# A change to a kernel

A Trainium2 kernel in Tile. Each change is traced through the code before it is run; then its result is given, and at the end why.

## The inputs

From the reference program:

~~~python
D_MODEL = 2048
BATCH = 1
SEQ = 256
DEPTH = 1
CHUNK = 64
Q_BLOCK = 128
ROPE_THETA = 10000.0
NORM_EPS = 1e-6
N_HEADS = 16
N_KV_HEADS = 4
HEAD_DIM = 128
ATTN_WIDTH = N_HEADS * HEAD_DIM
KV_WIDTH = N_KV_HEADS * HEAD_DIM
TOPK_MAX = 256
N_IDX_HEADS = 16
IDX_DIM = 64
SSM_EXPAND = 2
SSM_WIDTH = SSM_EXPAND * D_MODEL
SSM_HEAD_DIM = 64
SSM_HEADS = SSM_WIDTH // SSM_HEAD_DIM
SSM_GROUPS = 8
SSM_STATE = 128
CONV_WIDTH = 4
CONV_CH = SSM_WIDTH + 2 * SSM_GROUPS * SSM_STATE
D_FF = -(-8 * D_MODEL // (3 * 256)) * 256
IN_SIZES = (ATTN_WIDTH, KV_WIDTH, KV_WIDTH, N_IDX_HEADS * IDX_DIM, IDX_DIM, N_IDX_HEADS, SSM_WIDTH, CONV_CH, SSM_HEADS)
IN_COLS = sum(IN_SIZES)
kernel_name = 'hybrid_dsa_ssd_block'
_drawn_inputs = setup_inputs
def setup_inputs(seed: int = 0) -> dict:
    key = jax.random.key(seed)
    ks = jax.random.split(key, 20)
    f32 = jnp.float32
    L = DEPTH
    def nrm(k, shape, fan_in):
        return jax.random.normal(k, shape, f32) * (fan_in ** -0.5)
    def gain(k, shape):
        return 1.0 + 0.02 * jax.random.normal(k, shape, f32)
    dt0 = jnp.exp(jax.random.uniform(ks[8], (L, SSM_HEADS), f32, minval=math.log(1e-3), maxval=math.log(1e-1)))
    return {
        'x': jax.random.normal(ks[0], (BATCH, SEQ, D_MODEL), f32),
        'w_in': nrm(ks[1], (L, D_MODEL, IN_COLS), D_MODEL),
        'w_gate': nrm(ks[2], (L, D_MODEL, 2 * D_MODEL), D_MODEL),
        'w_attn_branch': nrm(ks[3], (L, ATTN_WIDTH, D_MODEL), ATTN_WIDTH),
        'w_ssm_branch': nrm(ks[4], (L, SSM_WIDTH, D_MODEL), SSM_WIDTH),
        'w_out': nrm(ks[5], (L, D_MODEL, D_MODEL), D_MODEL),
        'conv_w': nrm(ks[6], (L, CONV_WIDTH, CONV_CH), CONV_WIDTH),
        'conv_b': 0.02 * jax.random.normal(ks[7], (L, CONV_CH), f32),
        'dt_bias': dt0 + jnp.log(-jnp.expm1(-dt0)),
        'a_log': jnp.log(jax.random.uniform(ks[9], (L, SSM_HEADS), f32, minval=1.0, maxval=16.0)),
        'd_skip': 1.0 + 0.1 * jax.random.normal(ks[10], (L, SSM_HEADS), f32),
        'g_ssm_norm': gain(ks[11], (L, SSM_WIDTH)),
        'g_mix': gain(ks[12], (L, D_MODEL)),
        'g_ffn': gain(ks[13], (L, D_MODEL)),
        'w_ffn_in': nrm(ks[14], (L, D_MODEL, 2 * D_FF), D_MODEL),
        'w_ffn_out': nrm(ks[15], (L, D_FF, D_MODEL), D_FF),
        'g_final': gain(ks[16], (D_MODEL,)),
    }
def setup_inputs(seed=0):
    import zlib
    import numpy as np
    out = dict(_drawn_inputs(seed))
    spreads = {}
    factors = {'conv_b': 3.793, 'g_ssm_norm': 5.338, 'g_ffn': 4.174, 'g_final': 2.904}
    for name, (base, spread) in spreads.items():
        noise = np.random.default_rng([zlib.crc32(name.encode()), seed]).standard_normal(out[name].shape)
        drawn = base * np.exp(spread * noise) if base else spread * noise
        out[name] = __import__('jax').numpy.asarray(drawn.astype(out[name].dtype))
    for name, factor in factors.items():
        out[name] = (out[name] * factor).astype(out[name].dtype)
    return out
~~~

## The kernel

This version passes the check below. Parts that the changes do not touch are left out, as marked.

~~~python
import math
from contextlib import ExitStack, nullcontext
import concourse.bass as bass
import concourse.tile as tile
from concourse import mybir
from concourse._compat import with_exitstack
F32 = mybir.dt.float32
F32R = mybir.dt.float32r
AF = mybir.ActivationFunctionType
ALU = mybir.AluOpType
AX = mybir.AxisListType
P = 128
S = 256
T = S // P
D = 2048
KT = D // P
# ... lines 17 to 23 left out
GROUPS = 8
SH = 64
HPG = SH // GROUPS
DFF = 5632
NPAIR = DFF // 512
EPS = 1e-6
NEG_VIS = -3.0e38
NEG_SEL = -3.4028e38
NEG_BIAS = -1.0e30
# ... lines 33 to 39 stand in the diff
C_CB = 208
C_GF = 256
C_GS = 272
# ... lines 43 to 59 stand in the diff
    whi = ctx.enter_context(tc.tile_pool(name="whi", bufs=4))
# ... lines 61 to 74 stand in the diff
        uid[0] += 1
        return f"{s}_{uid[0]}"
    def big_t(shape, dt=F32, name="b"):
        return big.tile(shape, dt, tag="s8", name=nm(name))
    def mid_t(shape, dt=F32, name="m"):
        return mid.tile(shape, dt, tag="s4", name=nm(name))
    def ev_t(shape, name):
        return ev.tile(shape, F32, tag="ev", name=nm(name))
    def tr_t(shape, name="tr"):
        return trp.tile(shape, F32, tag="tr", name=nm(name))
    def sd_t(shape, name="sd"):
        return trp.tile(shape, F32, tag="tr", name=nm(name))
    jobs = []
    def advance(job):
        try:
            job[0] += next(job[1])
        except StopIteration:
            jobs.remove(job)
    def job_of(steps):
        job = [0, steps]
        jobs.append(job)
        advance(job)
        return job
    def tick(n):
        for job in list(jobs):
            job[0] -= n
            while job[0] <= 0 and job in jobs:
                advance(job)
    def finish(job):
        while job in jobs:
            advance(job)
    PRE = 3000
    hi_ops = []
    xt_sb = [big_t([P, 8, S], name="xt") for _ in range(2)]
    def load_xt(k0, k1):
        i = k0 // 8
        nc.sync.dma_start(xt_sb[i][:, k0 % 8 : k0 % 8 + k1 - k0, :], xt[:, k0:k1, :])
    kc = cp.tile([P, K_T], F32, name="kc")
    tabs = mid_t([P, K_N - K_T], name="tabs")
# ... lines 114 to 120 stand in the diff
    def ccol(base, i):
        return colp[:, base + i : base + i + 1]
    def rstd_of(ssq, n, name, eng=nc.gpsimd):
        w = ssq.shape[1]
        v = sm.tile([P, w], F32, tag="rv", name=nm("rv"))
        eng.tensor_scalar(v, ssq, 1.0 / n, EPS, ALU.mult, ALU.add)
        r = sm.tile([P, w], F32, tag=name, name=nm(name))
        nc.gpsimd.tensor_tensor(r, v, neg_half[:, :w], ALU.pow)
        q = sm.tile([P, w], F32, tag="rq", name=nm("rq"))
        eng.tensor_tensor(q, r, r, ALU.mult)
        if eng is nc.vector:
            eng.scalar_tensor_tensor(q, q, -0.5, v, ALU.mult, ALU.mult)
            eng.scalar_tensor_tensor(r, q, 1.5, r, ALU.add, ALU.mult)
        else:
            eng.tensor_tensor(q, q, v, ALU.mult)
            eng.tensor_scalar(q, q, -0.5, 1.5, ALU.mult, ALU.add)
            eng.tensor_tensor(r, r, q, ALU.mult)
        return r
    xtra = []
    turn = [0]
    def hl_tiles():
        turn[0] += 1
        if xtra and turn[0] % 5 == 0:
            return xtra[0].tile([P, 1024], F32R, tag="hi", name=nm("hi")), xtra[0].tile([P, 1024], F32R, tag="lo", name=nm("lo"))
        return whi.tile([P, 1024], F32R, tag="hi", name=nm("hi")), wlo.tile([P, 1024], F32R, tag="lo", name=nm("lo"))
    def gemm(w, first, widths, nk, lhs, before=None, late=0):
        W, two = sum(widths), len(widths) == 2
        per = 1 if two else 2
        cuts = [(sum(widths[:i]), n) for i, n in enumerate(widths)]
        ps = [[], []]
# ... lines 151 to 157 stand in the diff
            a, z = kt == 0, kt == nk - 1
            for x, b, start, stop in ((lh, rh, a, False), (lh, rl, False, False), (ll, rh, False, z)):
                for i in range(len(cuts)):
                    nc.tensor.matmul(ps[t][i], x, b[i], start=start, stop=stop)
            tick(3 * len(cuts))
        kt, nc_ = 0, nk // (2 * per)
        for c in range(nc_):
            if before is not None:
                before(c)
            with tc.high_priority(PRE):
                raw = wraw.tile([P, 4, 512], F32, tag="raw", name=nm("raw"))
                rawf = raw.rearrange("p k n -> p (k n)")
                if before is None or c > 0:
                    nc.sync.dma_start(rawf[:, : 2 * per * W], w[first + c])
                else:
                    for q in range(2):
                        first_load = nc.sync.dma_start(rawf[:, q * W : (q + 1) * W], w[first][:, q * W : (q + 1) * W])
# ... lines 175 to 180 left out
            for h in range(2):
                src = rawf[:, per * h * W : per * (h + 1) * W]
                with tc.high_priority(PRE):
                    if nk - late <= kt < nk - 8:
                        hi, lo = mid_t([P, 1024], F32R, name="hi"), mid_t([P, 1024], F32R, name="lo")
                    else:
                        hi, lo = hl_tiles()
# ... lines 188 to 207 left out
    def split(dst_hi, dst_lo, src, g=None):
        if g is None:
            nc.scalar.activation(dst_hi, src, AF.Copy)
            nc.vector.tensor_tensor(dst_lo, src, dst_hi.bitcast(F32), ALU.subtract)
        else:
            nc.scalar.activation(dst_hi, src, AF.Copy, scale=g)
            nc.vector.scalar_tensor_tensor(dst_lo, src, g, dst_hi.bitcast(F32), ALU.mult, ALU.subtract)
    def trans_split(src, dst_hi, dst_lo):
        for h in range(2):
            tp = tr_t([P, 2, S])
# ... lines 218 to 224 left out
    ua = [big_t([P, 2, 8, P], F32R, name="ua") for _ in range(4)]
    def xt_of(k):
        return xt_sb[k // 8][:, k % 8, :]
    def u_chunk(c, part=0):
# ... lines 229 to 232 left out
        with tc.high_priority(PRE):
# ... lines 234 to 236 left out
            for k in range(*ks):
                q, j = divmod(k, 4)
                hi, lo = (ua[q][:, i, 2 * j : 2 * j + 2, :].rearrange("p t n -> p (t n)") for i in range(2))
# ... lines 240 to 270 left out
    def rope_apply(dst, src, t, nh, half):
        cb, sb = (0, 128) if half == 64 else (256, 320)
        ct = rope[:, cb + t * half : cb + (t + 1) * half].unsqueeze(1)
        st = rope[:, sb + t * half : sb + (t + 1) * half].unsqueeze(1)
        tmp = smx.tile([P, 512], F32, tag="rtmp", name=nm("rtmp"))
        n = nh * 2 * half
        tv = tmp[:, :n].rearrange("p (h two d) -> p h two d", two=2, d=half)
        sv = src.rearrange("p (h two d) -> p h two d", two=2, d=half)
        dv = dst.rearrange("p (h two d) -> p h two d", two=2, d=half)
        sb_ = st.broadcast_to([P, nh, half])
        nc.vector.tensor_tensor(
            dst.rearrange("p (a d) -> p a d", d=half), src.rearrange("p (a d) -> p a d", d=half),
            ct.broadcast_to([P, 2 * nh, half]), ALU.mult,
        )
        nc.vector.tensor_tensor(tv[:, :, 0, :], sv[:, :, 1, :], sb_, ALU.mult)
        nc.vector.tensor_tensor(tv[:, :, 1, :], sv[:, :, 0, :], sb_, ALU.mult)
        nc.vector.tensor_tensor(dv[:, :, 0, :], dv[:, :, 0, :], tv[:, :, 0, :], ALU.subtract)
# ... lines 288 to 294 stand in the diff
    inits = [tabs[:, K_V0 - K_T : K_V0 - K_T + P], tabs[:, K_V1 - K_T : K_V1 - K_T + S]]
    seen = [False] * T
    def index_pairs(tok, npair, h0):
        for pr in range(npair):
            tq = tr_t([P, S])
            for t in range(T):
                nc.tensor.transpose(tq[:, t * P : (t + 1) * P], tok[:, t, pr * P : (pr + 1) * P], ident)
            tmp = mid_t([P, 2, S], F32R, name="qtmp")
            qh, ql = tmp[:, 0, :], tmp[:, 1, :]
            split(qh, ql, tq)
# ... lines 305 to 320 left out
    def head_steps():
        xsq = [big_t([P, 8, S], name="xsq") for _ in range(2)]
        part = smx.tile([P, 2, S], F32, tag="rtmp", name="part")
# ... lines 324 to 347 left out
        dl, e1, rest = wk0[:SH, 384:640], wk0[:SH, 640:896], wk0[:SH, 896:1024]
        r1, r2, ones, ea = wk1[:SH, 0:256], wk1[:SH, 256:512], wk1[:SH, 512:640], wk1[:SH, 640:641]
# ... lines 350 to 357 left out
        tp = tr_t([P, S])
        for t in range(T):
            nc.tensor.transpose(tp[:SH, t * P : (t + 1) * P], dtok[:, t, :], ident)
        nc.scalar.activation(dl, tp[:SH, :], AF.Identity, bias=headp[:, 0:1])
        nc.scalar.activation(e1, dl, AF.Abs)
        nc.scalar.activation(e1, e1, AF.Exp, scale=-1.0)
        nc.scalar.activation(ea, headp[:, 1:2], AF.Exp)
        nc.vector.tensor_scalar_add(r1, e1, 2.0)
        nc.vector.reciprocal(r1, r1)
        nc.vector.tensor_tensor(r1, r1, e1, ALU.mult)
        nc.vector.tensor_tensor(r2, r1, r1, ALU.mult)
        nc.vector.tensor_scalar(e1, r2, 1.0 / 17, None, ALU.mult)
        for d in (15, 13, 11, 9, 7, 5, 3):
            nc.vector.scalar_tensor_tensor(e1, e1, 1.0 / d, r2, ALU.add, ALU.mult)
        nc.vector.scalar_tensor_tensor(e1, e1, 1.0, r1, ALU.add, ALU.mult)
        nc.vector.tensor_scalar(e1, e1, 2.0, None, ALU.mult)
        nc.vector.scalar_tensor_tensor(r1, dl, 0.0, e1, ALU.max, ALU.add)
        nc.vector.tensor_scalar(r2, r1, ea, -1.0, ALU.mult, ALU.mult)
        nc.vector.memset(ones, 1.0)
        for t in range(T):
# ... lines 378 to 384 stand in the diff
        for t in range(T):
            nc.tensor.transpose(tp[:, t * P : (t + 1) * P], kdup[:, t, :], ident)
        nc.vector.tensor_copy(kbd[0:64, 0, :], tp[0:64, :])
        nc.vector.tensor_copy(kbd[64:128, 1, :], tp[64:128, :])
        split(kbd_h, kbd_l, kbd)
        yield 24
        yield from index_pairs(qi_a, 2, 12)
        yield 48
        tp = tr_t([P, 5, SH])
        for i, src in enumerate((r1[:, 0:P], r1[:, P:S], r2[:, 0:P], r2[:, P:S], rest)):
            nc.tensor.transpose(tp[:, i, :], src, ident[:SH, :SH])
        nc.vector.tensor_copy(dcols, tp)
    def scaled(v):
        for t in range(T):
            nc.scalar.activation(v[t], v[t], AF.Copy, scale=rs(t))
        return v
    def conv_steps(xk, cb, dst):
        for h in range(2):
            tp = tr_t([P, 2, S])
            for c in range(2):
# ... lines 405 to 419 stand in the diff
    def convs(v, cb, dst):
        for n in range(2):
            scaled(v[n])
        yield 24
        for n in range(2):
            yield from conv_steps(v[n], cb + n, dst[:, 4 * n : 4 * n + 4, :])
            yield 24
    def halves(raw, cuts):
        out = {}
        for i, n in cuts:
            hi, lo = (v[:, : n * 512] for v in hl_tiles())
            src = raw[:, i : i + n, :].rearrange("p k n -> p (k n)")
            hi_ops.append(nc.scalar.activation(hi, src, AF.Copy))
            nc.vector.tensor_tensor(lo, src, hi.bitcast(F32), ALU.subtract)
            for j in range(n):
                out[i + j] = hi[:, j * 512 : (j + 1) * 512], lo[:, j * 512 : (j + 1) * 512]
        return out
    nts = [0]
    def fetch(w, i, seven):
        with tc.high_priority(PRE):
            raw = wraw.tile([P, 4, 512], F32, tag="raw", name=nm("raw"))
            nc.sync.dma_start(raw.rearrange("p k n -> p (k n)"), w[i])
            if not seven:
                return halves(raw, ((0, 2), (2, 2)))
            b = halves(raw, ((0, 2),))
            nts[0] += 1
            ta = mid_t([P, 2, 512], name="ta")
            tb = xtra[0].tile([P, 2, 512], F32, tag="tb", name=nm("tb")) if xtra and nts[0] % 2 else mid_t([P, 2, 512], name="tb")
            nc.vector.tensor_tensor(ta, raw[:, 2:4, :], raw[:, 1:3, :], ALU.subtract)
            nc.vector.tensor_tensor(tb[:, 0, :], raw[:, 3, :], ta[:, 0, :], ALU.subtract)
            b["last"] = nc.vector.tensor_tensor(tb[:, 1, :], raw[:, 0, :], tb[:, 0, :], ALU.subtract)
            for base, t in ((6, tb), (4, ta)):
                for j, v in halves(t, ((0, 2),)).items():
# ... lines 453 to 459 stand in the diff
        left.update({i: 3 * (n7 + n1) for i in (2, 3, 4, 5)})
        if after is not None:
            left[5], left[8] = 3 * n7, 3 * n1
        ps = {}
        def prods(a, *uses):
            ah, al = a
            begun = set()
            for i, b in uses:
                if i not in ps:
                    if i == 8:
                        finish(after)
                    ps[i] = tr_t([P, 512], "p8") if i == 8 else mm.tile([P, 512], F32, tag="mm", name=nm(f"p{i}"))
                    begun.add(i)
            for x, part in ((ah, 0), (ah, 1), (al, 0)):
                for i, b in uses:
                    left[i] -= 1
# ... lines 476 to 485 stand in the diff
                b = ahead
            else:
                b = fetch(w, first + 2 * q + part, seven)
            if seven:
                prods(get(q, 0), (1, b[1]))
                prods(get(q, 2), (2, b[0]))
                prods(get(q, 9), (6, b[6]))
                prods(get(q, 3), (4, b[7]))
                prods(get(q, 1), (7, b[5]))
                prods(get(q, 8), (5, b[4]))
                prods(get(q, 12), (3, b[3]))
                continue
            k0 = 4 if quads[q] else 4 * part
            d0 = 10 if quads[q] else 8 + 2 * part
            for k in range(2):
                a1, a2 = get(q, k0 + 2 * k), get(q, k0 + 2 * k + 1)
                b0, b1 = b[2 * k], b[2 * k + 1]
                if after is not None:
                    prods(a1, (2, b0), (3, b1))
                    prods(a2, (4, b0), (8, b1))
                else:
                    prods(a1, (2, b0))
# ... lines 508 to 572 stand in the diff
            for t in range(T):
                rope_apply(qi[:, b, t, :], ps[b][t], t, 6, 32)
        yield 36
        for b in range(2):
            yield from index_pairs(qi[:, b], 3, 6 * b)
        for t in range(T):
            for r in range(TOPK // 8):
                m8 = sm.tile([P, 8], F32, tag="m8", name=nm("m8"))
                nc.vector.max(m8, isc[t])
                nc.vector.match_replace(isc[t], m8, isc[t], NEG_SEL)
            nc.vector.tensor_scalar(isc[t], isc[t], -3.2e38, NEG_BIAS, ALU.is_gt, ALU.mult)
    ps_i = gemm(w_i, 0, (384, 384), KT, lhs_u)
    finish(operands)
    index = job_of(index_steps(ps_i))
    for a, f in swaps:
        split(a[:, 0, 1, :], a[:, 1, 1, :], f)
    bT = big_t([P, 8, S], name="bT")
# ... lines 590 to 618 stand in the diff
        xs = mid_t([P, 4, S], name="xsc")
        yield from conv_steps(xk, g, xs)
        yield 40
        xdt = mid_t([P, T, 512], name="xdt")
        hs = slice(g * HPG, (g + 1) * HPG)
        for t in range(T):
            tp = tr_t([P, 512])
            for c in range(4):
                nc.tensor.transpose(tp[:, c * P : (c + 1) * P], xs[:, c, t * P : (t + 1) * P], ident)
            nc.vector.tensor_tensor(
                xdt[:, t, :].rearrange("p (h d) -> p h d", d=64), tp.rearrange("p (h d) -> p h d", d=64),
                dcols[:, t, hs].unsqueeze(2).broadcast_to([P, HPG, 64]), ALU.mult,
            )
# ... lines 632 to 648 stand in the diff
            for m in range(2):
                for k, lo, n in ((0, 0, S), (1, S, P)):
                    for c in range(2):
                        hh = 2 * m + c
                        h = 4 * q + hh
                        nc.tensor.matmul(
                            yp[64 * c : 64 * c + 64, m, k * P :], xdt[:, k, h * 64 : (h + 1) * 64], E[:, hh, lo : lo + n],
                            start=(k == 0), stop=(k == 1),
                        )
            for m in range(2):
                k = 2 * q + m
                nc.vector.scalar_tensor_tensor(
                    xs[:, k, :], xs[:, k, :], ccol(C_DS, 4 * g + k), yp[:, m, :], ALU.mult, ALU.add
                )
        yield 18
        yh = mid_t([P, 4, S], F32R, name="yh")
        yl = mid_t([P, 4, S], F32R, name="yl")
        for h in range(2):
            tp = tr_t([P, 2, S])
# ... lines 668 to 680 left out
        part = smx.tile([P, 512], F32, tag="rtmp", name=nm("ysq"))[:, :S]
# ... lines 682 to 686 left out
        sq = sm.tile([P, T], F32, tag="ssq", name=nm("ssq"))
        nc.vector.tensor_copy(sq, sqp)
        res.extend((rstd_of(sq, 512, "rsg"), yh, yl))
    def ssm_out(g, job, res):
        finish(job)
        r, yh, yl = res
        for nb in range(0, 4, 2):
            ps = gemm(w_sb, 4 * g + nb, (512, 512), 4, lambda k, t: (yh[:, k, t * P : (t + 1) * P], yl[:, k, t * P : (t + 1) * P]))
            for t in range(T):
                for n in range(2):
                    a = acc[t][:, (nb + n) * 512 : (nb + n + 1) * 512]
                    if g == 0:
                        nc.scalar.activation(a, ps[n][t], AF.Copy, scale=r[:, t : t + 1])
                    else:
                        nc.vector.scalar_tensor_tensor(a, ps[n][t], r[:, t : t + 1], a, ALU.mult, ALU.add)
    pend = None
    for g in range(GROUPS):
# ... lines 704 to 710 stand in the diff
    finish(index)
    def heads_T(tok, dst):
        for h in range(2):
            tp = tr_t([P, 2, S])
            for c in range(2):
                for t in range(T):
                    o = (2 * h + c) * P
                    nc.tensor.transpose(tp[:, c, t * P : (t + 1) * P], tok[:, t, o : o + P], ident)
            nc.scalar.activation(dst[:, 2 * h : 2 * h + 2, :], tp, AF.Copy)
            yield 9
    vh = big_t([P, 2, T, 512], F32R, name="vh")
    kTt = mid_t([P, 4, S], name="kT")
    def key_steps(k, v):
        kt_ = mid_t([P, T, 512], name="ktok")
        for t in range(T):
            rope_apply(kt_[:, t, :], k[t], t, 4, 64)
            split(vh[:, 0, t, :], vh[:, 1, t, :], v[t], rs(t))
        yield 48
# ... lines 729 to 735 stand in the diff
    ya_lo = [big_t([P, 8, S], F32R, name="yal") for _ in range(2)]
    def attn_steps(j, q, sg):
        qt = mid_t([P, T, 512], name="qtok")
        for t in range(T):
            rope_apply(qt[:, t, :], q[t], t, 4, 64)
            nc.scalar.activation(sg[t], sg[t], AF.Sigmoid, scale=rs(t))
            a = acc[t][:, j * 512 : (j + 1) * 512]
            nc.vector.tensor_tensor(a, a, sg[t], ALU.mult)
        yield 30
        qT = mid_t([P, 4, S], name="qT")
        yield from heads_T(qt, qT)
        scs = []
        for t in range(T):
            n = P * (t + 1)
            sc = mid_t([P, 4, S], name="sc")
            scs.append(sc)
# ... lines 752 to 774 left out
        for t in range(T):
            pTs = []
            for s in range(t + 1):
                tp = tr_t([P, 512])
                for h in range(4):
                    nc.tensor.transpose(tp[:, h * P : (h + 1) * P], scs[t][:, h, s * P : (s + 1) * P], ident)
                pT = mid_t([P, 2, 512], F32R, name="pT")
                split(pT[:, 0, :], pT[:, 1, :], tp)
                pTs.append(pT)
                yield 12
            av = sd_t([P, 4, P], name="av")
            avf = av.rearrange("p h q -> p (h q)")
            jd = slice(j * HD, (j + 1) * HD)
            for s, pT in enumerate(pTs):
                nc.tensor.matmul(avf, vh[:, 0, s, jd], pT[:, 0, :], start=(s == 0), stop=False)
                nc.tensor.matmul(avf, vh[:, 0, s, jd], pT[:, 1, :], start=False, stop=False)
                nc.tensor.matmul(avf, vh[:, 1, s, jd], pT[:, 0, :], start=False, stop=(s == t))
            i, o = divmod(4 * j, 8)
            split(ya_hi[i][:, o : o + 4, t * P : (t + 1) * P], ya_lo[i][:, o : o + 4, t * P : (t + 1) * P], av)
            yield 12
    attn = None
    for j in range(NKV):
# ... lines 797 to 809 stand in the diff
    smx_ctx.close()
    xtra.append(ctx.enter_context(tc.tile_pool(name="xtra", bufs=1, reuse_waits="tile")))
    lhs_ya = lhs_of(ya_hi, ya_lo)
    mT, made = [], []
    def merge_steps(nb, ps):
        m = [big_t([P, 2, 4, S], F32R, name="mT") for _ in range(2)]
        mT.extend(m)
        for t in range(T):
            for n in range(2):
                sg = sga[nb + n]
                a = acc[t][:, (nb + n) * 512 : (nb + n + 1) * 512]
                nc.vector.tensor_tensor(sg[t], ps[n][t], sg[t], ALU.mult)
                nc.vector.tensor_tensor(a, a, sg[t], ALU.add)
        yield 36
        for n in range(2):
            yield from trans_split(lambda t, c: acc[t][:, (nb + n) * 512 + c : (nb + n) * 512 + c + P], m[n][:, 0], m[n][:, 1])
            yield 12
    for nb in range(0, 4, 2):
        made.append(job_of(merge_steps(nb, gemm(w_ab, 4 * nb, (512, 512), KT, lhs_ya))))
    def quad_steps(q, ops):
        f = big_t([P, 16, P], name="opf")
        for h in range(2):
            tp = tr_t([P, 2, S])
# ... lines 833 to 843 left out
        sub = lambda o, a, b: nc.vector.tensor_tensor(o, a, b, ALU.subtract)
        pairs = f[:, 0:8, :].rearrange("p (k t) n -> p k t n", t=T)
# ... lines 846 to 859 left out
        def get(i):
# ... lines 861 to 874 left out
    def out_steps(nb, ps, xr, behind, wait):
# ... lines 876 to 885 left out
    for nb in range(0, 4, 2):
        xr = [ev_t([P, T, 512], "xr") for _ in range(2)]
        for n in range(2):
            for t in range(T):
                nc.gpsimd.dma_start(xr[n][:, t, :], x[t * P : (t + 1) * P, (nb + n) * 512 : (nb + n + 1) * 512])
        ps = gemm(w_o, 4 * nb, (512, 512), KT, lhs_m)
        if nb == 2:
            ahead = fetch(w_f1, 0, QUADS[0])
        quads_made = job_of(out_steps(nb, ps, xr, ahead["last"] if nb == 2 else None, 24 if nb == 2 else 36))
        if nb == 0:
            first_made = quads_made
    finish(first_made)
    ssq2 = sm.tile([P, T], F32, tag="ssq", name="ssq_h")
    nc.vector.tensor_reduce(ssq2, sq4, AX.X, ALU.add)
    rstd2 = cp.tile([P, T], F32, name="rstd2")
    nc.vector.tensor_copy(rstd2, rstd_of(ssq2, D, "rs0"))
    def op_of(q, i):
# ... lines 903 to 908 stand in the diff
        f = xtra[0].tile([P, 7, P], F32, tag="f", name=nm("actf")) if seven else None
        for h in range(2):
            yield waits[h]
            tp = tr_t([P, 2, S])
            for c in range(2):
                for t in range(T):
                    o = (2 * h + c) * P
                    nc.tensor.transpose(tp[:, c, t * P : (t + 1) * P], src(t, o), ident)
            tv = tp.rearrange("p c (t n) -> p (c t) n", t=T)
            if seven and h == 0:
                nc.scalar.activation(f[:, 0:4, :], tv, AF.Copy)
# ... lines 920 to 924 left out
                split(a[:, 0, 0:4, :], a[:, 1, 0:4, :], f[:, 0:4, :])
# ... lines 926 to 929 left out
        def get(i):
# ... lines 931 to 937 left out
    def pair(p, seven, ext, waits):
        ps = block7(w_f1, 8 * p, QUADS, op_of, ahead if p == 0 else None)
        xa, xb = ev_t([P, T, 512], "xa"), ev_t([P, T, 512], "xb")
        x1, x2, x3, x4 = xa[:, 0, :], xa[:, 1, :], xb[:, 0, :], xb[:, 1, :]
        r0, r1 = rstd2[:, 0:1], rstd2[:, 1:2]
        add = lambda o, i, b: nc.vector.tensor_tensor(o, ps[i], b, ALU.add)
# ... lines 944 to 957 left out
        return job_of(act_steps(lambda t, o: (x2, x3)[t][:, o : o + P], seven, ext, waits, made)), made
    def act_of(act, i):
        job, made = act
        finish(job)
        return made[0](i)
    def down7(first, quads, acts, after):
        for b in range(2):
            ps = block7(w_f2, first + 2 * len(quads) * b, quads, lambda q, i: act_of(acts[q], i), None, after)
            xa, xb = ev_t([P, T, 512], "xa"), ev_t([P, T, 512], "xb")
            x1, x2, x3, x4 = xa[:, 0, :], xa[:, 1, :], xb[:, 0, :], xb[:, 1, :]
# ... lines 968 to 985 left out
    first = 0
    for p0, p1, quads in PAIR_GROUPS:
# ... lines 988 to 992 left out
        for p in range(p0, p1):
            i = p - p0
            seven = quads is not None and quads[i]
# ... lines 996 to 1011 left out
        for nb in (0, 2, 3):
            last, two = nb == 3, nb == 0
            ps = gemm(w_f2, first, (512, 512) if two else (512,), 4 * (p1 - p0), lhs_a, late=12 if last else 0)
# ... lines 1015 to 1029 left out
        for nb in range(4):
# ... lines 1031 to 1036 left out
def _layout(inp):
    import numpy as np
    def f(name):
        return np.asarray(inp[name])
    def pack(w, cols, k0=0, k1=None):
        b = w[k0:k1, cols[0] : cols[1]]
        n = cols[1] - cols[0]
        c = b.shape[0] // 512
        return b.reshape(c, 4, 128, n).transpose(0, 2, 1, 3).reshape(c, 128, 4 * n)
    x = f("x")[0]
    w_in = f("w_in")[0]
    wg, wab, wsb, wo = f("w_gate")[0], f("w_attn_branch")[0], f("w_ssm_branch")[0], f("w_out")[0]
    wf1, wf2 = f("w_ffn_in")[0], f("w_ffn_out")[0]
    a = {}
    a["xt"] = np.ascontiguousarray(x.reshape(S, KT, P).transpose(2, 1, 0))
    a["x"] = np.ascontiguousarray(x)
# ... lines 1053 to 1059 stand in the diff
        for base, tab in ((cb, np.cos(ang)), (sb, np.sin(ang))):
            cst[:, base : base + dim] = tab.reshape(T, P, dim // 2).transpose(1, 0, 2).reshape(P, dim)
    qpos = np.arange(P)
    for t, base in ((0, K_V0), (1, K_V1)):
        lim = ((qpos + t * P) // 64 + 1) * 64
# ... lines 1065 to 1070 stand in the diff
        np.repeat(f("d_skip")[0], 64).reshape(32, P).T], axis=1))
    a["heads"] = np.ascontiguousarray(np.stack([f("dt_bias")[0], f("a_log")[0]], axis=1))
    a["gfin"] = np.ascontiguousarray(f("g_final"))
    def pack2(n0, n1):
        b = np.concatenate([n0, n1], axis=1)
        n = b.shape[1]
        return b.reshape(-1, 2, 128, n).transpose(0, 2, 1, 3).reshape(-1, 128, 2 * n)
    def blocks(w, k0=0, k1=None):
        return np.concatenate([pack2(w[k0:k1, s : s + 512], w[k0:k1, s + 512 : s + 1024]) for s in range(0, D, 1024)])
    def pack7(n0, n1, quads):
        t = []
        for q, seven in enumerate(quads):
            r = [(n0[k * 128 : (k + 1) * 128], n1[k * 128 : (k + 1) * 128]) for k in range(4 * q, 4 * q + 4)]
            t.append(np.concatenate([r[1][0], r[0][0], r[0][1], r[1][1]] if seven else [*r[0], *r[1]], axis=1))
            t.append(np.concatenate([*r[2], *r[3]], axis=1))
        return np.stack(t)
# ... lines 1087 to 1090 left out
    pairs = [(u_cols(12368), u_cols(12880)), (u_cols(13392), u_cols(13904))]
# ... lines 1092 to 1103 left out
        for p0, p1, quads in PAIR_GROUPS if quads is not None for b in range(0, D, 1024)
# ... lines 1105 to 1107 left out
def kernel(**inputs):
# ... lines 1109 to 1115 left out
    for name, a in _layout(inputs).items():
        arrays[f"in_{name}_dram"] = a
        args.append(nc.dram_tensor(f"in_{name}_dram", a.shape, _mybir.dt.from_np(a.dtype), kind="ExternalInput").ap())
    args.append(nc.dram_tensor("out_0_dram", (S, D), _mybir.dt.float32, kind="ExternalOutput").ap())
# ... lines 1120 to 1123 left out
~~~

## The check

Each version is built for the chip and then run in the instruction-level simulator with its race detector on. The run must end, and the outputs must be finite and agree with the reference within bounds. A version can fail by a data race, a semaphore race, a deadlock, NaN or inf, wrong values, a read of memory that it has not written, or a refusal by the build. The simulator fills memory that was never written with NaN and refuses most reads of bytes that still belong to an earlier tile. Tile gives a tile its slot at its first write; tiles of one tag take their slots in the order in which the code first writes them, while other ready work may be reordered; a deadlock over slots is found when the kernel is built. The race detector takes semaphore waits and drains, with what follows from them, as order. Queue order serves between TensorE's matmuls and transposes, except in the row-tile case below; on another engine it does not order a compute instruction's write after an earlier compute instruction's read, whatever the distance. It also counts as data races, when nothing orders them, two engines on one PSUM bank and 32-partition quadrant, reads included; two matmuls from different row tiles of one tiling mode into one bank and quadrant; and two Pool instructions in which different Q7 cores both read or both write the same 16 partitions, the cores being counted from each operand's start partition. A wait on an engine's compute instruction covers its earlier compute instructions. Most reads of SBUF or PSUM bytes last written under another tensor's name are refused, padding included.

## Change 1, to the kernel above

~~~diff
--- before.py
+++ after.py
@@ -33,7 +33,7 @@
 PAIR_GROUPS = ((0, 4, (1, 1, 1, 0)), (4, 8, (1, 1, 1, 0)), (8, 11, None))
 QUADS = (1, 1, 1, 0)
 MIX = (1, 1, 0, 0)
-ORDER = ((3, 0), (3, 1), (0, 0), (0, 1), (1, 0), (1, 1), (2, 0), (2, 1))
+ORDER = ((2, 0), (2, 1), (0, 0), (1, 0), (0, 1), (1, 1), (3, 0), (3, 1))
 N7 = sum(MIX)
 C_GM = 0
 C_CW = 16
@@ -43,17 +43,16 @@
 C_DS = 304
 C_N = 336
 K_ID = 0
-K_TRI = 128
-K_T = 256
-K_CA = 256
-K_SA = 384
-K_CI = 512
-K_SI = 576
-K_V0 = 640
-K_V1 = 768
-K_N = 1024
+K_T = 128
+K_CA = 128
+K_SA = 256
+K_CI = 384
+K_SI = 448
+K_V0 = 512
+K_V1 = 640
+K_N = 896
 @with_exitstack
-def hybrid_block(ctx, tc, xt, x, consts, cols, heads, gfin, w_a, w_i, w_m, w_g, w_ab, w_sb, w_o, w_f1, w_f2, out):
+def hybrid_block(ctx, tc, xt, x, consts, mask, cols, heads, gfin, w_a, w_i, w_m, w_g, w_ab, w_sb, w_o, w_f1, w_f2, out):
     nc = tc.nc
     cp = ctx.enter_context(tc.tile_pool(name="cp", bufs=1))
     wraw = ctx.enter_context(tc.tile_pool(name="wraw", bufs=3))
@@ -61,14 +60,15 @@
     wlo = ctx.enter_context(tc.tile_pool(name="wlo", bufs=4))
     big = ctx.enter_context(tc.tile_pool(name="big", bufs=11))
     mid = ctx.enter_context(tc.tile_pool(name="mid", bufs=8))
-    ev = ctx.enter_context(tc.tile_pool(name="ev", bufs=2))
+    ev = ctx.enter_context(tc.tile_pool(name="ev", bufs=4))
     sm = ctx.enter_context(tc.tile_pool(name="sm", bufs=2))
     smx_ctx = ctx.enter_context(ExitStack())
     smx = smx_ctx.enter_context(tc.tile_pool(name="smx", bufs=2))
     dp = ctx.enter_context(tc.tile_pool(name="dp", bufs=1, space=bass.MemoryType.DRAM))
     uop = smx_ctx.enter_context(tc.tile_pool(name="uop", bufs=1))
-    mm = ctx.enter_context(tc.tile_pool(name="mm", bufs=7, space=bass.MemoryType.PSUM, reuse_waits="tile"))
-    trp = ctx.enter_context(tc.tile_pool(name="trp", bufs=1, space=bass.MemoryType.PSUM, reuse_waits="tile"))
+    pctx = ctx.enter_context(ExitStack())
+    mm = pctx.enter_context(tc.tile_pool(name="mm", bufs=4, space=bass.MemoryType.PSUM))
+    trp = pctx.enter_context(tc.tile_pool(name="trp", bufs=4, space=bass.MemoryType.PSUM))
     ctx.enter_context(tc.manual_schedule(engines={mybir.EngineType.PE}))
     uid = [0]
     def nm(s):
@@ -114,7 +114,6 @@
     colp = cp.tile([P, C_N], F32, name="colp")
     headp = cp.tile([SH, 2], F32, name="headp")
     ident = kc[:, K_ID : K_ID + P]
-    tri = kc[:, K_TRI : K_TRI + P]
     neg_half = cp.tile([P, T], F32, name="neg_half")
     nc.gpsimd.memset(neg_half, -0.5)
     nc.scalar.activation(cp.tile([P, T], F32, name="early"), neg_half, AF.Copy)
@@ -151,7 +150,7 @@
         held = []
         def one(t, kt, hi, lo, o):
             if not ps[t]:
-                ps[t] = [mm.tile([P, 512], F32, tag="mm", name=nm("mm"))[:, :n] for n in widths]
+                ps[t] = [(mm.tile([P, 512], F32, tag="mm", name=nm("mm")) if two else tr_t([P, 512], "mm"))[:, :n] for n in widths]
             lh, ll = lhs(kt, t)
             rh = [hi[:, o + c : o + c + n] for c, n in cuts]
             rl = [lo[:, o + c : o + c + n] for c, n in cuts]
@@ -288,7 +287,7 @@
         nc.vector.tensor_tensor(dv[:, :, 1, :], dv[:, :, 1, :], tv[:, :, 1, :], ALU.add)
     widx = smx.tile([P, T, NIDX], F32, tag="widx", bufs=1, name="widx")
     dcols = cp.tile([P, 5, SH], F32, name="dcols")
-    acum_d = dp.tile([SH, S], F32, name="acum_d")
+    acum_d = dp.tile([SH, 384], F32, name="acum_d")
     kbd_h = mid_t([P, 2, S], F32R, name="kbdh")
     kbd_l = mid_t([P, 2, S], F32R, name="kbdl")
     isc = [cp.tile([P, P * (t + 1)], F32, name=f"isc{t}") for t in range(T)]
@@ -378,7 +377,8 @@
             nc.vector.tensor_tensor_scan(dl[:, t * P : (t + 1) * P], ones, r2[:, t * P : (t + 1) * P], 0.0, ALU.mult, ALU.add)
         nc.vector.tensor_scalar(rest, dl[:, 0:P], -1.0, dl[:, P - 1 : P], ALU.mult, ALU.add)
         nc.vector.tensor_scalar(r2, dl, -1.0, None, ALU.mult)
-        nc.gpsimd.dma_start(acum_d, dl)
+        nc.gpsimd.dma_start(acum_d[:, 0:S], dl)
+        nc.gpsimd.dma_start(acum_d[:, S:384], dl[:, P:S])
         kbd = mid_t([P, 2, S], name="kbd")
         nc.gpsimd.memset(kbd, 0.0)
         tp = tr_t([P, S])
@@ -405,15 +405,16 @@
                 for t in range(T):
                     o = (2 * h + c) * P
                     nc.tensor.transpose(tp[:, c, t * P : (t + 1) * P], xk[t][:, o : o + P], ident)
-            for c in range(2):
-                ch = cb * 4 + 2 * h + c
-                a = dst[:, 2 * h + c, :]
-                nc.scalar.activation(a, tp[:, c, :], AF.Identity, scale=ccol(C_CW, 3 * 48 + ch), bias=ccol(C_CB, ch))
+            k = 2 * h
+            with tc.high_priority(2 * PRE):
+                for c in range(2):
+                    ch = cb * 4 + k + c
+                    nc.scalar.activation(dst[:, k + c, :], tp[:, c, :], AF.Identity, scale=ccol(C_CW, 3 * 48 + ch), bias=ccol(C_CB, ch))
                 for j in (2, 1, 0):
                     d = 3 - j
-                    nc.vector.scalar_tensor_tensor(
-                        a[:, d:], tp[:, c, : S - d], ccol(C_CW, j * 48 + ch), a[:, d:], ALU.mult, ALU.add
-                    )
+                    for c in range(2):
+                        a = dst[:, k + c, d:]
+                        nc.vector.scalar_tensor_tensor(a, tp[:, c, : S - d], ccol(C_CW, j * 48 + cb * 4 + k + c), a, ALU.mult, ALU.add)
             if h == 0:
                 yield 24
         nc.scalar.activation(dst, dst, AF.Silu)
@@ -453,7 +454,7 @@
                     b[base + j] = v
             b.update(halves(raw, ((3, 1),)))
             return b
-    def block7(w, first, quads, get, ahead=None, after=None, order=None):
+    def block7(w, first, quads, get, ahead=None, after=None):
         n7 = sum(quads)
         n1 = 4 * len(quads) - 2 * n7
         left = {i: 3 * n7 for i in (1, 6, 7)}
@@ -476,10 +477,9 @@
                     nc.tensor.matmul(ps[i], x, b[part], start=i in begun, stop=left[i] == 0)
                     begun.discard(i)
             tick(3 * len(uses))
-        if order is None:
-            order = [(q, part) for q in range(len(quads)) for part in range(2)]
-            if after is not None:
-                order[1:3] = order[2:0:-1]
+        order = [(q, part) for q in range(len(quads)) for part in range(2)]
+        if after is not None:
+            order[1:3] = order[2:0:-1]
         for q, part in order:
             seven = quads[q] and part == 0
             if q == part == 0 and ahead is not None:
@@ -508,65 +508,82 @@
                     prods(a2, (4, b0), (5, b1))
                     prods(get(q, d0 + k), (3, b1))
         return ps
-    def merged(ps, alloc=ev_t):
-        xa, xb = alloc([P, T, 512], name="xa"), alloc([P, T, 512], name="xb")
-        x1, x2, x3, x4 = xa[:, 0, :], xa[:, 1, :], xb[:, 0, :], xb[:, 1, :]
+    def mixed(w, first, alloc=ev_t):
+        left = {1: 3 * N7, 5: 3 * N7, 6: 3 * N7, 7: 3 * N7, (1, 1): 3 * (KT - 2 * N7)}
+        left.update({c: 3 * (KT - N7) for c in ((0, 0), (0, 1), (1, 0))})
+        ps = {}
+        def prods(a, *uses):
+            begun = set()
+            for i, b in uses:
+                if i not in ps:
+                    ps[i] = tr_t([P, 512], f"p{i}") if isinstance(i, int) else mm.tile([P, 512], F32, tag="mm", name=nm("c"))
+                    begun.add(i)
+            for x, part in ((a[0], 0), (a[0], 1), (a[1], 0)):
+                for i, b in uses:
+                    left[i] -= 1
+                    nc.tensor.matmul(ps[i], x, b[part], start=i in begun, stop=left[i] == 0)
+                    begun.discard(i)
         add = lambda o, i, b: nc.vector.tensor_tensor(o, ps[i], b, ALU.add)
+        done = 0
+        for j, (q, part) in enumerate(ORDER):
+            seven = MIX[q] and part == 0
+            b = fetch(w, first + 2 * q + part, seven)
+            if seven:
+                for i, l, r in ((1, 0, 1), ((0, 0), 2, 0), (6, 9, 6), ((1, 0), 3, 7), (7, 1, 5), (5, 8, 4), ((0, 1), 12, 3)):
+                    prods(op_u(q, l), (i, b[r]))
+                done += 1
+                if done == N7:
+                    xa, xb = alloc([P, T, 512], name="xa"), alloc([P, T, 512], name="xb")
+                    x1, x2, x3, x4 = xa[:, 0, :], xb[:, 0, :], xa[:, 1, :], xb[:, 1, :]
+                    with tc.high_priority(2 * PRE):
+                        nc.scalar.activation(x1, ps[1], AF.Copy)
+                        add(x2, 6, x1)
+                        add(x3, 7, x2)
+                        add(x4, 5, x3)
+                        add(x2, 5, x2)
+                continue
+            steps = [(k, t) for k in range(2) for t in range(T)]
+            if j in (0, len(ORDER) - 1):
+                steps.sort(key=lambda u: u[1])
+            k0 = 0 if not MIX[q] and part == 0 else 4
+            for k, t in steps:
+                prods(op_u(q, k0 + 2 * k + t), ((t, 0), b[2 * k]), ((t, 1), b[2 * k + 1]))
+                tick(6)
         with tc.high_priority(2 * PRE):
-            nc.scalar.activation(x1, ps[1], AF.Copy)
-            add(x2, 6, x1)
-            add(x3, 7, x2)
-            add(x1, 2, x1)
-            add(x4, 4, x3)
-            add(x2, 5, x2)
-            add(x3, 5, x3)
-            add(x2, 3, x2)
-        return (x1, x4), (x2, x3)
+            for o, c in ((x1, (0, 0)), (x2, (0, 1)), (x3, (1, 0)), (x4, (1, 1))):
+                add(o, c, o)
+        return (x1, x3), (x2, x4)
     us = uop.tile([P, N7, 2, 3, P], F32R, name="us")
-    ud = uop.tile([P, 2, KT - 2 * N7, P], F32R, name="ud")
     swaps = []
-    def dpos(q):
-        return sum(2 if n else 4 for n in MIX[:q])
     def operand_steps():
         yield 60
-        for q in (3, 0, 1, 2):
+        for q in range(N7):
             f = big_t([P, 16, P], name="uf")
-            for k in range(4):
+            for k in range(2):
                 o = f[:, 2 * k : 2 * k + 2, :].rearrange("p t n -> p (t n)")
                 nc.scalar.activation(o, xt_of(4 * q + k), AF.Copy, scale=ccol(C_GM, 4 * q + k))
-            pairs = f[:, 0:8, :].rearrange("p (k t) n -> p k t n", t=T)
             sub = lambda o, a, b: nc.vector.tensor_tensor(o, a, b, ALU.subtract)
-            d0 = dpos(q)
-            if MIX[q]:
-                nc.vector.tensor_tensor(f[:, 8, :], f[:, 1, :], f[:, 3, :], ALU.add)
-                sub(f[:, 9, :], f[:, 8, :], f[:, 0, :])
-                sub(f[:, 10, :], f[:, 2, :], f[:, 9, :])
-                sub(f[:, 11:13, :], pairs[:, 2:4, 0, :], pairs[:, 2:4, 1, :])
-                sub(f[:, 13, :], f[:, 0, :], f[:, 1, :])
-                split(us[:, q, 0], us[:, q, 1], f[:, 8:11, :])
-                split(ud[:, 0, d0 : d0 + 2, :], ud[:, 1, d0 : d0 + 2, :], f[:, 11:13, :])
-                swaps.append((ua[q], f[:, 13, :]))
-            else:
-                sub(f[:, 8:12, :], pairs[:, :, 0, :], pairs[:, :, 1, :])
-                split(ud[:, 0, d0 : d0 + 4, :], ud[:, 1, d0 : d0 + 4, :], f[:, 8:12, :])
+            nc.vector.tensor_tensor(f[:, 8, :], f[:, 1, :], f[:, 3, :], ALU.add)
+            sub(f[:, 9, :], f[:, 8, :], f[:, 0, :])
+            sub(f[:, 10, :], f[:, 2, :], f[:, 9, :])
+            sub(f[:, 13, :], f[:, 0, :], f[:, 1, :])
+            split(us[:, q, 0], us[:, q, 1], f[:, 8:11, :])
+            swaps.append((ua[q], f[:, 13, :]))
             yield 24
     def op_u(q, i):
         if i < 8:
             return ua[q][:, 0, i, :], ua[q][:, 1, i, :]
-        if i in (8, 9, 12) and MIX[q]:
-            j = {8: 0, 9: 1, 12: 2}[i]
-            return us[:, q, 0, j, :], us[:, q, 1, j, :]
-        j = dpos(q) + i - (10 if MIX[q] else 8)
-        return ud[:, 0, j, :], ud[:, 1, j, :]
+        j = {8: 0, 9: 1, 12: 2}[i]
+        return us[:, q, 0, j, :], us[:, q, 1, j, :]
     head = job_of(head_steps())
     operands = job_of(operand_steps())
     mblk = 0
-    def pair_u(w=None):
+    def pair_u(w=None, alloc=ev_t):
         nonlocal mblk
         if w is None:
             mblk += 1
-            return block7(w_m, 8 * (mblk - 1), MIX, op_u, order=ORDER)
-        return block7(w_g, w, MIX, op_u, order=ORDER)
+            return mixed(w_m, 8 * (mblk - 1), alloc)
+        return mixed(w_g, w, alloc)
     def index_steps(ps):
         qi = big_t([P, 2, T, 384], name="qi")
         for b in range(2):
@@ -590,29 +607,33 @@
     cT = big_t([P, 8, S], name="cT")
     v = pair_u()
     finish(head)
-    conv_b = job_of(convs(merged(v), 8, bT))
+    conv_b = job_of(convs(v, 8, bT))
     v = pair_u()
     finish(conv_b)
-    conv_c = job_of(convs(merged(v), 10, cT))
+    conv_c = job_of(convs(v, 10, cT))
     acc = [big_t([P, D], name="acc") for _ in range(T)]
     def ssm_scores(g):
         cps = tr_t([P, 384])
         nc.tensor.matmul(cps[:, 0:S], bT[:, g, 0:P], cT[:, g, :], start=True, stop=True)
         nc.tensor.matmul(cps[:, S:384], bT[:, g, P:S], cT[:, g, P:S], start=True, stop=True)
         cbm = smx.tile([P, 384], F32, tag="cbm", name=nm("cbm"))
-        nc.vector.tensor_tensor(cbm[:, 0:P], cps[:, 0:P], tri, ALU.mult)
-        nc.scalar.activation(cbm[:, P:S], cps[:, P:S], AF.Copy)
-        nc.vector.tensor_tensor(cbm[:, S:384], cps[:, S:384], tri, ALU.mult)
+        nc.scalar.activation(cbm, cps, AF.Copy)
         return cbm
     def ssm_steps(g, xk, z, res):
         scaled(xk)
         for t in range(T):
             nc.scalar.activation(z[t], z[t], AF.Silu, scale=rs(t))
-        abc = big_t([P, HPG, S], name="abc")
-        nc.gpsimd.dma_start(
-            abc.rearrange("p h s -> p (h s)"),
-            acum_d[g * HPG : (g + 1) * HPG, :].rearrange("h s -> (h s)").partition_broadcast(P),
-        )
+        Es = []
+        for q in range(2):
+            E = big_t([P, 4, 384], name="E")
+            Es.append(E)
+            nc.gpsimd.dma_start(E, mask.unsqueeze(1).broadcast_to([P, 4, 384]))
+            h = g * HPG + 4 * q
+            nc.gpsimd.dma_start(
+                E.rearrange("p h s -> p (h s)"),
+                acum_d[h : h + 4, :].rearrange("h s -> (h s)").partition_broadcast(P),
+                accum_op=ALU.add,
+            )
         yield 6
         cbm = ssm_scores(g)
         yield 12
@@ -632,17 +653,11 @@
             if t == 0:
                 yield 14
         for q in range(2):
-            E = big_t([P, 4, 384], name="E")
+            E = Es[q]
             for hh in range(4):
-                av = abc[:, 4 * q + hh, :]
                 h = g * HPG + 4 * q + hh
-                for lo, ao, i in ((0, 0, 2), (S, P, 3)):
-                    nc.vector.tensor_scalar(
-                        E[:, hh, lo : lo + P], av[:, ao : ao + P], dcols[:, i, h : h + 1], 0.0, ALU.add, ALU.min
-                    )
-                nc.scalar.activation(E[:, hh, P:S], av[:, P:S], AF.Exp, bias=dcols[:, 4, h : h + 1])
-            diag = E.rearrange("p h (b n) -> p h b n", b=3)[:, :, 0::2, :]
-            nc.scalar.activation(diag, diag, AF.Exp)
+                for o, i in ((0, 2), (P, 4), (S, 3)):
+                    nc.scalar.activation(E[:, hh, o : o + P], E[:, hh, o : o + P], AF.Exp, bias=dcols[:, i, h : h + 1])
             nc.vector.tensor_tensor(E, E, cbm.unsqueeze(1).broadcast_to([P, 4, 384]), ALU.mult)
             yield 30 - 10 * q
             yp = sd_t([P, 2, S], name="yp")
@@ -704,7 +719,7 @@
         v = pair_u()
         finish(conv_c if pend is None else pend[1])
         res = []
-        job = job_of(ssm_steps(g, *merged(v), res))
+        job = job_of(ssm_steps(g, *v, res))
         if pend is not None:
             ssm_out(*pend)
         pend = (g, job, res)
@@ -729,7 +744,7 @@
         yield from heads_T(kt_, kTt)
     v = pair_u()
     finish(pend[1])
-    keys = job_of(key_steps(*merged(v)))
+    keys = job_of(key_steps(*v))
     ssm_out(*pend)
     finish(keys)
     ya_hi = [big_t([P, 8, S], F32R, name="yah") for _ in range(2)]
@@ -797,13 +812,13 @@
         v = pair_u()
         if attn is not None:
             finish(attn)
-        attn = job_of(attn_steps(j, *merged(v)))
+        attn = job_of(attn_steps(j, *v))
     sga = []
     for nb in range(0, 4, 2):
-        v = pair_u(4 * nb)
+        gate = pair_u(4 * nb, ev_t if nb == 0 else mid_t)
         if nb == 2:
             finish(attn)
-        for v in merged(v, ev_t if nb == 0 else mid_t):
+        for v in gate:
             for t in range(T):
                 nc.scalar.activation(v[t], v[t], AF.Sigmoid, scale=rs(t))
             sga.append(v)
@@ -903,6 +918,9 @@
         if len(ops) <= q:
             finish(quads_made)
         return ops[q](i)
+    pctx.close()
+    mm = ctx.enter_context(tc.tile_pool(name="mmf", bufs=7, space=bass.MemoryType.PSUM, reuse_waits="tile"))
+    trp = ctx.enter_context(tc.tile_pool(name="trf", bufs=1, space=bass.MemoryType.PSUM, reuse_waits="tile"))
     sq5 = sm.tile([P, T, 5], F32, tag="sq5", bufs=1, name="sq5")
     def act_steps(src, seven, ext, waits, made):
         a = big_t([P, 2, 8, P], F32R, name="act")
@@ -1053,7 +1071,6 @@
     tok = np.arange(S, dtype=np.float32)
     cst = np.zeros((P, K_N), np.float32)
     cst[:, K_ID : K_ID + P] = np.eye(P, dtype=np.float32)
-    cst[:, K_TRI : K_TRI + P] = np.triu(np.ones((P, P), np.float32))
     for dim, cb, sb in ((HD, K_CA, K_SA), (IDX, K_CI, K_SI)):
         inv = np.float32(10000.0) ** (-np.arange(0, dim, 2, dtype=np.float32) / np.float32(dim))
         ang = tok[:, None] * inv[None, :].astype(np.float32)
@@ -1065,6 +1082,8 @@
         n = P * (t + 1)
         cst[:, base : base + n] = np.where(np.arange(n)[None, :] < lim[:, None], 0.0, NEG_VIS)
     a["consts"] = cst
+    future = np.where(np.triu(np.ones((P, P), np.float32)) > 0, 0.0, NEG_BIAS).astype(np.float32)
+    a["mask"] = np.ascontiguousarray(np.concatenate([future, np.zeros((P, P), np.float32), future], axis=1))
     a["cols"] = np.ascontiguousarray(np.concatenate([
         f("g_mix")[0].reshape(KT, P).T, f("conv_w")[0].reshape(4 * 48, P).T, f("conv_b")[0].reshape(48, P).T,
         f("g_ffn")[0].reshape(KT, P).T, f("g_ssm_norm")[0].reshape(32, P).T,
~~~

### Trace

1. The diff in order.
 - `ORDER` changes, and `K_TRI` is dropped, so `K_T` is 128 and `K_N` is 896. A `mask` input is added.
 - `ev` goes from 2 to 4 bufs. `mm` goes from 7 banks to 4 and `trp` from 1 to 4, both under `pctx`. `tri` is removed.
 - `gemm` takes its accumulators from `mm` for two widths and from `tr_t` for one width.
 - `acum_d` becomes [64, 384] in DRAM, written by two DMAs.
 - `conv_steps` interleaves its two channels at high priority. `block7` loses `order`.
 - `mixed` replaces `block7` plus `merged`, with ints 1, 5, 6, 7 in `tr` and four cells in `mm`. `ud` is removed and `operand_steps` shrinks.
 - `ssm_scores` copies without a triangle. `E` is filled by a mask DMA and an accumulating DMA.
 - Callers take the pairs of `mixed` directly.
 - Before `act_steps`, `pctx.close()` runs and `mm`, `trp` are rebound to 7 and 1 banks.
 - `_layout` drops the triangle and adds `mask`.

2. SBUF space. `ev` tiles are 1024 fp32, 4096 B, so growth is 8192 B. `ud` was 2*12*128*4 = 12288 B, and `kc` shrinks by 512 B. While `smx` and `uop` are open the total falls by 4608 B. After `smx_ctx.close()` the printed `xtra` tags are hi 4096, lo 4096, tb 4096 and f 3584, 15872 B. Of the printed tags, the closed pools of the old version held us 6144 + ud 12288 + rtmp 4096 + cbm 3072 + widx 128 = 25728 B. By the printed tags the late phase is therefore 25728 - 15872 = 9856 B below the old peak, less 8192 + 512 saved: 9856 - 7680 = 2176 B still below it. Tags on left-out lines cannot be counted. No refusal follows from the printed lines.

3. Counts in `mixed`. N7 = 2 and KT = 16. Cell (0,0) starts with 3*14 = 42. Non-seven entries of `ORDER` are (2,0), (2,1), (0,1), (1,1), (3,0), (3,1), each with two k, which is 12 uses. The two seven blocks add one use each: 14 uses, 42 matmuls. Cell (1,1) has 12 uses, 36 matmuls, equal to 3*(16-4). Each int gets two uses, 6 matmuls. `stop` falls on the last one of each. Counts close.

4. Algebra of `mixed`. The old results were x1 = p1+p2, x2 = p1+p6+p5+p3, x3 = p1+p6+p7+p5, x4 = p1+p6+p7+p4, returned as (x1,x4),(x2,x3). Now p2, p4 and p3 go straight into (0,0), (1,0) and (0,1). Then x1 = p1, x2 = p1+p6+p5, x3 = p1+p6+p7, x4 = p1+p6+p7+p5, each with its cell added. The return `(x1, x3), (x2, x4)` is n0 over t, then n1 over t. The non-seven operands are plain `ua` slots 4..7, or 0..7 for quads 2 and 3, which `swaps` (slot 1 of quads 0 and 1) never touches. Values match.

5. Banks in `mixed`. Could jobs hold `tr` slots while four ints want them? The seven blocks (0,0) and (1,0) are adjacent and call no `tick`, so no job issues PE work between the first use of int 1 and the evacuation in `done == N7`. The printed jobs evacuate their `tp` before the next `yield`. Some job bodies are left out. The old `trp` had one slot, which makes a job holding one across a yield unlikely. Nothing printed contradicts it.

6. `E`. Is the accumulating DMA legal? It is issued from `nc.gpsimd`; the Trainium skill's DMA page allows accumulation on SWDGE only, and warns that the earlier write must be awaited. Both DMAs write the tile `E`, a write-after-write that the framework tracks and covers with a semaphore. DRAM columns 0:256 hold the cumulative sum and 256:384 repeat its second half, matching blocks (0, P, S) with biases 2, 4, 3. The mask is 0 or -1e30, and exp gives 0 above the causal edge. The unmasked exponents are non-positive. A later multiply by `cbm` stays finite.

7. Reopening PSUM. `tr_t` and `gemm` read `trp` and `mm` as variables of `hybrid_block`, so `mm = ctx.enter_context(...)` and `trp = ctx.enter_context(...)` rebind them for every later call. After that point `tr_t` draws from "trf", `bufs=1`. Total banks are 7 + 1 = 8. The users of `tr_t` after this are the act jobs, `block7`'s p8, and any one-width `gemm`.

8. Is a one-width `gemm` called after the reopening? The last group is (8, 11, None), and the loop reads `for nb in (0, 2, 3)` with `two = nb == 0` and `ps = gemm(w_f2, first, (512, 512) if two else (512,), 4 * (p1 - p0), lhs_a, late=12 if last else 0)`. So nb = 2 is one width, nk = 12, late = 0. In the old kernel its two accumulators came from `mm` with 7 slots.

9. Slots for nb = 2. `if not ps[t]: ps[t] = [... tr_t([P, 512], "mm")...]` makes one tile for t = 0 and one for t = 1, both with tag "tr" in a pool of one slot. The t = 0 tile takes the slot at its first matmul (kt = 0) and gets its last (`z`) at kt = 11. It is released only after the reader that follows `gemm`. The t = 1 tile needs the same slot at its own first matmul.

10. Could every t = 1 matmul come after kt = 11 of t = 0? The call order of `one` and the use of `held` are in left-out lines, so the question is tested through the weights. With per = 2, each half supplies a hi/lo pair for two kt, so 12 kt need six pairs. With late = 0, the test `nk - late <= kt < nk - 8` is 12 <= kt < 4, never true, so all six come from `hl_tiles()`. That gives four slots in `whi`/`wlo`, and at most one more in `xtra` (bufs=1, every fifth turn). Deferring all of t = 1 would keep six pairs live in at most five slots, which itself cannot proceed, and the old kernel passed. So some t = 1 matmul precedes the last t = 0 matmul.

11. The PE is under `manual_schedule(engines={mybir.EngineType.PE})`, so its order is the code's. The first t = 1 matmul waits for the single "tr" slot. That slot is freed after t = 0's accumulator is read, which needs the t = 0 matmul at kt = 11, queued behind the waiting one. The cycle is closed. No other engine can break it.

12. For nb = 3, late = 12 = nk. kt 0..3 use `mid_t` and kt 4..11 use four hl pairs, so t = 1 may be fully deferred there, and one slot might do. That does not rescue nb = 2.

13. Remaining places. The one-width gemms before `pctx.close()` have four "tr" slots. `block7` with p8 has 7 + 1, as before. `conv_steps` keeps the tap order 2, 1, 0 per channel, with the activation first.

14. Weighing. The cycle at nb = 2 is certain on every schedule and is met when the build places slots, before any simulation of races or values. An SBUF refusal is only conceivable through unseen tags. The forecast is that the build finds a deadlock over the single slot of "trf".

Verdict before the run: it deadlocks (chance of passing: 4 in 100).

### Result

The version deadlocked.

~~~text
DeadlockException: Deadlock detected!
Tile hi_3072_15962 (needed by I-15964, InstActivation from kernel.py::190) is waiting for a slot of tag 'hi' of pool 'xtra' (bufs=1); all of that tag's slots are held by hi_3058_15876.
Tile mm_3061_15884 (needed by I-15885, InstMatmult from kernel.py::160) is waiting for a slot of tag 'tr' of pool 'trf' (bufs=1); all of that tag's slots are held by mm_3060_15880.
Tile hi_3083_16011 (needed by I-16013, InstActivation from kernel.py::190) is waiting for a slot of tag 'hi' of pool 'whi' (bufs=4); all of that tag's slots are held by hi_3062_15894, hi_3065_15912, hi_3067_15928, hi_3070_15946.
If the tiles on a line above must be live at the same time, raise bufs= for their tag or give some of them another tag.
  line 1139, in kernel: with _tile.TileContext(nc, schedule_with_timeline_sim=True) as tc:
~~~

## Trying a fix

Steps 8 to 11 found this fault: mm_3061_15884 is the t = 1 accumulator and mm_3060_15880 the t = 0 one holding the single 'tr' slot of 'trf'. The waits for 'hi' slots likely follow from the stalled PE. One-width accumulators must come from 'mmf' there.

~~~diff
--- before.py
+++ after.py
@@ -151,5 +151,5 @@
         def one(t, kt, hi, lo, o):
             if not ps[t]:
-                ps[t] = [(mm.tile([P, 512], F32, tag="mm", name=nm("mm")) if two else tr_t([P, 512], "mm"))[:, :n] for n in widths]
+                ps[t] = [(mm.tile([P, 512], F32, tag="mm", name=nm("mm")) if two or xtra else tr_t([P, 512], "mm"))[:, :n] for n in widths]
             lh, ll = lhs(kt, t)
             rh = [hi[:, o + c : o + c + n] for c, n in cuts]
~~~

`xtra` is filled before the two-width `w_ab` gemms, so every printed one-width gemm after the reopening draws from the seven slots of 'mmf', as in the passing kernel, while earlier ones keep the four 'tr' slots. No space is added. The remaining risk is a fault that the deadlock hid: a race on banks handed over at `pctx.close()`, the accumulating DMA into `E`, or a value error. The trace found none of these, so a pass is likely. Chance of passing: 82 in 100.

The patched version passed the check.

The run confirms that one-width accumulators from 'mmf' end the deadlock and that nothing hidden behind it fails the check. It does not separate nb 2 from nb 3, and the patched version was not run on a chip. The patch cures the fault, adds no order and keeps the change's earlier use of 'tr'. An explicit pool choice at the last `w_f2` calls would also do; `xtra` only stands for the late phase.

## Why change 1 failed

The deciding rule comes from the code and the message: a pool of one slot cannot serve two accumulators when the fixed PE order wants the second before the first's last matmul. Before the change, `gemm` always drew from `mm`, so seven slots protected these calls.

On a chip. The build stops while the instructions are being ordered, so no program exists and nothing reaches a chip.

The trace in hindsight. The forecast was right, by the real cause. Steps 7 to 11 decided it. One list is too short: step 7 names the later users of `tr_t` but omits the job `quads_made`, which can still be pending at `pctx.close()`. `op_of` calls `finish(quads_made)` when `ops` is short, and `quad_steps`, which takes `ops`, draws its `tp` from `tr_t`. The call of `quad_steps` lies in left-out lines, so that it runs inside this job is inferred. The omission does not touch the deadlock. Step 10 rests on left-out lines (`held`, the order of `one`) and infers by slot counting that some t = 1 matmul comes early. The message shows it more sharply: the two accumulators are named in direct succession, ahead of `hi_3062`, so t = 1 likely began on the first pair. The patched version settles the doubts in steps 2, 5 and 6 (SBUF space, "tr" slots in `mixed`, the accumulating DMA into `E`) for the simulator.

To carry over. When a change reopens a PSUM pool with fewer slots and a helper picks its pool by a flag, list every call after the reopening and count the accumulators each keeps open at once against that pool's `bufs`, with the PE in code order.
